# A change to a kernel

A Trainium2 kernel in raw Bass. Each change is traced through the code before it is run; then its result is given, and at the end why.

## The inputs

From the reference program:

~~~python
D_MODEL = 1024
BATCH = 1
SEQ = 256
DEPTH = 2
HEAD_DIM = 64
ATT_WIDTH = D_MODEL // 2
ATT_HEADS = ATT_WIDTH // HEAD_DIM
SG_WIDTH = D_MODEL // 4
SG_GROUPS = 4
SG_GROUP_DIM = SG_WIDTH // SG_GROUPS
CONV_WIDTH = D_MODEL // 4
MIX_WIDTH = ATT_WIDTH + SG_WIDTH + CONV_WIDTH
Q_OFF = 0
K_OFF = Q_OFF + ATT_WIDTH
V_OFF = K_OFF + ATT_WIDTH
SGU_OFF = V_OFF + ATT_WIDTH
SGV_OFF = SGU_OFF + SG_WIDTH
CA_OFF = SGV_OFF + SG_WIDTH
CG_OFF = CA_OFF + CONV_WIDTH
IN_COLS = CG_OFF + CONV_WIDTH
MOBA_BLOCK = 256
MOBA_TOPK = 3
Q_CHUNK = 128
SG_CHUNK = 128
CONV_TAPS = 31
ROPE_THETA = 10000.0
N_EXPERTS = 16
N_EXPERT_GROUPS = 4
EXPERTS_PER_GROUP = N_EXPERTS // N_EXPERT_GROUPS
TOP_K = 2
D_EXPERT = D_MODEL // 2
LN_EPS = 1e-5
NEG = -1e30
DEEPNORM_ALPHA = (2.0 * DEPTH) ** 0.25
DEEPNORM_BETA = (8.0 * DEPTH) ** -0.25
kernel_name = "hymba_moba_gmlp_conformer_grouped_moe"
_drawn_inputs = setup_inputs
def setup_inputs(seed: int = 0) -> dict:
    key = jax.random.key(seed)
    ks = jax.random.split(key, 24)
    f32 = jnp.float32
    nrm = lambda k, shape, sc: jax.random.normal(k, shape, f32) * sc
    gain = lambda k, shape: 1.0 + 0.02 * jax.random.normal(k, shape, f32)
    return {
        "x": jax.random.normal(ks[0], (BATCH, SEQ, D_MODEL), f32),
        "ln_in_g": gain(ks[1], (D_MODEL,)),
        "ln_in_b": nrm(ks[2], (D_MODEL,), 0.02),
        "w_in": nrm(ks[3], (DEPTH, D_MODEL, IN_COLS), D_MODEL ** -0.5),
        "w_out": nrm(ks[4], (DEPTH, MIX_WIDTH, D_MODEL), MIX_WIDTH ** -0.5 * DEEPNORM_BETA),
        "sg_ln_g": gain(ks[5], (DEPTH, SG_WIDTH)),
        "sg_ln_b": nrm(ks[6], (DEPTH, SG_WIDTH), 0.02),
        "sg_w": nrm(ks[7], (DEPTH, SG_GROUPS, SG_CHUNK, SG_CHUNK), SG_CHUNK ** -0.5),
        "sg_b": gain(ks[8], (DEPTH, SG_GROUPS, SG_CHUNK)),
        "conv_w": nrm(ks[9], (DEPTH, CONV_TAPS, CONV_WIDTH), CONV_TAPS ** -0.5),
        "conv_b": nrm(ks[10], (DEPTH, CONV_WIDTH), 0.02),
        "conv_ln_g": gain(ks[11], (DEPTH, CONV_WIDTH)),
        "conv_ln_b": nrm(ks[12], (DEPTH, CONV_WIDTH), 0.02),
        "ln_mix_g": gain(ks[13], (DEPTH, D_MODEL)),
        "ln_mix_b": nrm(ks[14], (DEPTH, D_MODEL), 0.02),
        "w_router": nrm(ks[15], (D_MODEL, N_EXPERTS), D_MODEL ** -0.5),
        "router_bias": nrm(ks[16], (N_EXPERTS,), 0.01),
        "w_gate": nrm(ks[17], (DEPTH, N_EXPERTS, D_MODEL, D_EXPERT), D_MODEL ** -0.5),
        "w_up": nrm(ks[18], (DEPTH, N_EXPERTS, D_MODEL, D_EXPERT), D_MODEL ** -0.5),
        "w_down": nrm(ks[19], (DEPTH, N_EXPERTS, D_EXPERT, D_MODEL), D_EXPERT ** -0.5 * DEEPNORM_BETA),
        "ln_ffn_g": gain(ks[20], (DEPTH, D_MODEL)),
        "ln_ffn_b": nrm(ks[21], (DEPTH, D_MODEL), 0.02),
    }
def setup_inputs(seed=0):
    import zlib
    import numpy as np
    out = dict(_drawn_inputs(seed))
    spreads = {}
    factors = {'sg_ln_g': 14.596,
     'sg_ln_b': 17.202,
     'sg_b': 4.627,
     'conv_b': 3.012,
     'conv_ln_g': 4.413,
     'conv_ln_b': 8.0}
    for name, (base, spread) in spreads.items():
        noise = np.random.default_rng([zlib.crc32(name.encode()), seed]).standard_normal(out[name].shape)
        drawn = base * np.exp(spread * noise) if base else spread * noise
        out[name] = __import__('jax').numpy.asarray(drawn.astype(out[name].dtype))
    for name, factor in factors.items():
        out[name] = (out[name] * factor).astype(out[name].dtype)
    return out
~~~

## The kernel

This version passes the check below. Parts that the changes do not touch are left out, as marked.

~~~python
import math
from contextlib import ExitStack
import numpy as np
import concourse.bass as bass
from concourse import mybir
ALU = mybir.AluOpType
ACT = mybir.ActivationFunctionType
AX_X = mybir.AxisListType.X
AX_XY = mybir.AxisListType.XY
F32 = mybir.dt.float32
BF16 = mybir.dt.bfloat16
I32 = mybir.dt.int32
F32R = mybir.dt.float32r
P = 128
SEQ = 256
TB = SEQ // P
D = 1024
KC = D // P
# ... lines 19 to 28 left out
EXPERTS = 16
EGROUPS = 4
PER_GROUP = EXPERTS // EGROUPS
DE = 512
FC = DE // P
PAIRS = EXPERTS // 2
SLOTS = 64
ROUNDS = SEQ // SLOTS
# ... lines 37 to 40 left out
BANK = 512
STRIP = 32
UNIT = 4096
RING = 9
MORE_RING = 8
SLABS = 5 + 2
PAIR_UNITS = 6
LAYER_UNITS = SLABS + PAIR_UNITS * PAIRS
SLAB_COLS = [2048, 0, 512, 1536, 1024]
GROUP = 4
# ... lines 51 to 57 stand in the diff
TR_ACT, TR_DVE = TURNED + 3, TURNED + 1
T_WRT = 0
T_COS = T_WRT + KC * STRIP
T_SIN, T_IOTA, T_TIE, T_ID, T_FOLD = T_COS + 64, T_COS + 128, T_COS + 192, T_COS + 208, T_COS + 336
COL_NORMS = 2 * DEPTH
T_COL = T_FOLD + EXPERTS
T_TAPS = T_COL + COL_NORMS * 2 * KC
T_SGB = T_TAPS + CB * (DEPTH * TAPS + DEPTH)
T_BIAS = T_SGB + DEPTH * GROUPS
T_COLS = T_BIAS + EXPERTS
# ... lines 68 to 74 left out
def small_table(ln_in_g, ln_in_b, conv_w, conv_b, sg_b, ln_mix_g, ln_mix_b, w_router, router_bias, ln_ffn_g, ln_ffn_b):
# ... lines 76 to 82 left out
    t[:, T_IOTA:T_IOTA + SLOTS] = 1 + np.arange(SLOTS)
    t[:, T_TIE:T_TIE + 16] = (np.arange(4)[None, :] < np.arange(4)[:, None]).reshape(-1)
# ... lines 85 to 87 left out
    t[:, T_WRT:T_COS].reshape(P, KC, STRIP)[:, :, 0:EXPERTS] = w_router.reshape(P, KC, EXPERTS)
    cols = t[:, T_COL:T_TAPS].reshape(P, COL_NORMS, 2, KC)
# ... lines 90 to 92 left out
    for n in range(COL_NORMS):
        for i in range(2):
            cols[:, n, i, :] = norms[n][i].reshape(P, KC)
    taps = t[:, T_TAPS:T_SGB].reshape(P, CB, DEPTH * TAPS + DEPTH)
    taps[:, :, 0:DEPTH * TAPS] = conv_w.reshape(DEPTH * TAPS, CB, P).transpose(2, 1, 0)
    taps[:, :, DEPTH * TAPS:] = conv_b.reshape(DEPTH, CB, P).transpose(2, 1, 0)
    t[:, T_SGB:T_BIAS] = sg_b.reshape(DEPTH * GROUPS, P).T
# ... lines 100 to 107 left out
def weight_units(w_in, w_out, w_gate, w_up, w_down):
    units = np.empty((DEPTH, LAYER_UNITS, P, UNIT), np.float32)
    for l in range(DEPTH):
        for i, col in enumerate(SLAB_COLS):
            slab = w_in[l].reshape(P, KC, -1)[:, :, col:col + BANK]
            if i == 0:
                slab = slab.reshape(P, KC, 2, CV)[:, :, ::-1, :].transpose(0, 2, 1, 3)
            units[l, i] = slab.reshape(P, UNIT)
        for i in range(2):
            units[l, 5 + i] = w_out[l].reshape(KC, P, D)[:, :, i * BANK:(i + 1) * BANK].transpose(1, 0, 2).reshape(P, UNIT)
# ... lines 118 to 125 stand in the diff
        def sb(name, shape, dt=F32):
            return ctx.enter_context(nc.sbuf_tensor(name, [P] + shape, dt))
        def sem(name):
            return ctx.enter_context(nc.semaphore(name))
        bank = [ctx.enter_context(nc.psum_tensor(f"bank{i}", [P, BANK], F32)) for i in range(8)]
        ring = sb("ring", [RING, UNIT])
        ring_at = nc.sbuf_base - 4 * RING * UNIT
        h = sb("h", [TB, D])
        acc = h
        mix = sb("mix", [TB, D])
        mix_at = nc.sbuf_base - 4 * TB * D
# ... lines 137 to 146 left out
        piece_area = sb("piece_area", [2 * TB * D - TB * 2 * SG])
# ... lines 148 to 150 left out
        ln_par = sb("ln_par", [2, D])
# ... lines 152 to 169 left out
        stats = sb("stats", [TB, 2, 6])
# ... lines 171 to 197 left out
        hidT = area_b[:, 1536:2048].rearrange("p (c s) -> p c s", c=FC)
        unread = area_b[:, 2464:2720]
        orders = area_b[:, 0:3 * P]
# ... lines 201 to 205 left out
        w_split = [nc.alloc_sbuf_tensor_at(f"w_split{i}", [P, 2, BANK], F32R,
# ... lines 207 to 212 left out
        in_hi = [nc.alloc_sbuf_tensor_at(f"in_hi{i}", [P, BANK], F32R, offset=at) for i, at in enumerate(in_hi_at)]
        in_slots = sorted({(l * LAYER_UNITS + 1 + n) % RING for l in range(DEPTH) for n in range(2)})
        in_lo = {at: nc.alloc_sbuf_tensor_at(f"in_lo{at}", [P, UNIT], F32R, offset=ring_at + 4 * UNIT * at) for at in in_slots}
# ... lines 216 to 218 left out
        n_hi = nc.alloc_sbuf_tensor_at("n_hi", [P, TB, D], F32R, offset=uv_at)
        n_lo = nc.alloc_sbuf_tensor_at("n_lo", [P, TB, D], F32R, offset=uv_at + 4 * TB * D)
        y_hi = nc.alloc_sbuf_tensor_at("y_hi", [P, D], F32R, offset=mix_at)
        y_lo = nc.alloc_sbuf_tensor_at("y_lo", [P, D], F32R, offset=mix_at + 4 * D)
        ident = loaded[:, T_ID:T_ID + P]
        iota = loaded[:, T_IOTA:T_IOTA + SLOTS]
# ... lines 225 to 233 left out
        used = sem("used")
# ... lines 235 to 282 left out
        w_rt_scaled = sem("w_rt_scaled")
        shift_pe = sem("shift_pe")
        shift_copied = sem("shift_copied")
        strips_pe = sem("strips_pe")
        strips_copied = sem("strips_copied")
        residual_ready = sem("residual_ready")
        router_pe = sem("router_pe")
        score_in = sem("score_in")
        router_exp = sem("router_exp")
        mask_ready = sem("mask_ready")
# ... lines 293 to 298 stand in the diff
        class Pass:
            def __init__(self, name, used_sem, landed_sems, unit0, used0, pair0, rounds):
                self.ring = RING if name == "main" else MORE_RING
                self.unit0 = unit0
                self.load0 = unit0
                self.used0 = used0
                self.pair0 = pair0
                self.main = name == "main"
                self.rounds = rounds
                self.used = used_sem
                self.landed = landed_sems
# ... lines 310 to 316 stand in the diff
            m = Pass("main", used, landed, l * LAYER_UNITS + SLABS, l * LAYER_UNITS + SLABS, l * PAIRS, 1)
            m.s = main_sems
            more_used = sem(f"more{l}_used")
            more_landed = [sem(f"more{l}_landed{i}") for i in range(MORE_RING)]
            o = Pass("more", more_used, more_landed, 0, MORE_RING, 0, ROUNDS - 1)
            o.s = moe_sems(f"more{l}")
            o.s["renumber"] = sem(f"more{l}_renumber")
            passes.append((m, o))
        def unit_at(n):
            return ring[:, n % RING, :]
# ... lines 327 to 332 left out
        def _(sp):
# ... lines 334 to 336 left out
            def load_ln_rows(i):
                sp.dma_start(ln_par[:, :, :].rearrange("p i n -> p (i n)"), bcast_row(ln_rows[i], 2 * D)).then_inc(par_in, 16)
            def load_slab(l, i, n):
                if n >= RING:
                    sp.wait_ge(used, n - RING + 1)
                src = units[l, i]
                if n == 0:
                    sp.dma_start(unit_at(n)[:, 0:UNIT // 2], src[:, 0:UNIT // 2]).then_inc(first_half_in, 16)
                    load_ln_rows(0)
                    sp.dma_start(unit_at(n)[:, UNIT // 2:], src[:, UNIT // 2:]).then_inc(landed[0], 16)
                else:
                    sp.dma_start(unit_at(n), src).then_inc(landed[n % RING], 16)
            def load_pairs(l, ps, pairs, rnd, it):
                for j in range(pairs):
                    for u in range(PAIR_UNITS):
                        k = PAIR_UNITS * j + u
                        turn = rnd * (ITERS * GROUP * PAIR_UNITS) + it * (GROUP * PAIR_UNITS)
                        if not ps.main or ps.used0 + k >= ps.ring:
                            sp.wait_ge(ps.used, turn + (ps.used0 + k - ps.ring + 1))
                        at = (ps.unit0 + k) % ps.ring
                        if ps.main:
                            src = units[l, SLABS + k]
                        else:
                            src = units[l, bass.ds(it * (GROUP * PAIR_UNITS) + (SLABS + k), 1)].rearrange("o p n -> p (o n)")
                        sp.dma_start(ring[:, at, :], src).then_inc(ps.landed[at], 16)
# ... lines 362 to 364 left out
            for l in range(DEPTH):
                main, more = passes[l]
# ... lines 367 to 372 left out
                load_pairs(l, main, PAIRS, 0, 0)
# ... lines 374 to 377 left out
                with sp.If(n > SLOTS):
                    sp.wait_ge(used, (l + 1) * LAYER_UNITS)
                    sp.sem_inc(more.used, MORE_RING)
# ... lines 381 to 383 left out
                    sp.wait_ge(more.used, MORE_RING + (ROUNDS - 1) * PAIRS * PAIR_UNITS)
            sp.wait_ge(result_ready, 1)
            sp.dma_start(out[0, 0:P, :], h[:, 0, :]).then_inc(out_done, 16)
            for n in range(2):
                half = slice(n * BANK, (n + 1) * BANK)
# ... lines 389 to 392 left out
        def _(pe):
# ... lines 394 to 397 left out
            def turn(src, b):
                for half in range(2):
                    dst = bank[2 * b + half]
                    for c in range(4):
                        mm = pe.transpose(dst[:, c * P:(c + 1) * P], src[:, b, 4 * half + c::KC], ident)
# ... lines 403 to 422 left out
            def block_slab(n, b, dst):
# ... lines 424 to 428 left out
                if b == TB - 1:
                    mm.then_inc(used, 1)
                return mm
            def product(l, i, b):
# ... lines 433 to 437 left out
                for k, (x, part) in enumerate(((x_hi, 0), (x_hi, 1), (x_lo, 0))):
                    mm = pe.matmul(bank[4 + 2 * b + n][:, :], x[:, k0, b * P:(b + 1) * P], w[:, part, :],
                                   start=k0 == 0 and k == 0, stop=k0 == KC - 1 and k == 2)
                    if k0 == KC - 1 and b == 0 and k == 0:
                        mm.then_inc(used, 1)
# ... lines 443 to 445 left out
            def in_product(l, i, b):
# ... lines 447 to 452 left out
                w_hi, w_lo = in_hi[i % IN_SPLITS][:, :], in_lo[(l * LAYER_UNITS + 1 + n) % RING][:, c * BANK:(c + 1) * BANK]
# ... lines 454 to 458 left out
                if b == TB - 1 and c == KC - 1:
                    mm.then_inc(used, 1)
            def rows_slab(n, banks):
                for b in range(TB):
                    block_slab(n, b, bank[banks[b]])
            def experts(l, ps, pairs, rnd, it):
                s = ps.s
                pairs_before = rnd * PAIRS + it * GROUP
                groups_before = rnd * ITERS + it
                def nth(name, j, k=1, per=1):
                    pe.wait_ge(s[name], pairs_before * per + ((ps.pair0 + j) * per + k))
                def nth_group(name, g, k, per):
                    pe.wait_ge(s[name], groups_before * per + ((ps.pair0 // GROUP + g) * per + k))
                def landed_unit(k):
                    at = (ps.unit0 + k) % ps.ring
                    turns = rnd * (ITERS * TURNS * 16) + it * (TURNS * 16)
                    pe.wait_ge(ps.landed[at], turns + 16 * ((ps.load0 + k) // ps.ring + 1))
                    return ring[:, at, :]
                def first_gather(part, chunks):
                    for b in range(TB):
                        nth_group("pick", 0, b + 1, TB)
                        pe.wait_ge(n_hi_ready if part is n_hi else n_lo_ready, TB * l + b + 1)
                        for c in chunks:
                            mm = pe.matmul(bank[GATHER_BANKS[c]][:, :], part[:, b, c::KC], pick[:, b, :],
                                           start=b == 0 and part is n_hi, stop=b == TB - 1 and part is n_lo)
                            if b == TB - 1 and part is n_lo:
                                mm.then_inc(s["gathered"], 1)
                def gather(g, chunks):
                    for c in chunks:
                        if c >= 2:
                            nth_group("xe", g, c - 1, KC)
                        elif c == 0 and g:
                            nth("back", GROUP * g - 1)
                            nth("slot_gate", GROUP * g - 1)
                        for b in range(TB):
                            if c == 0:
                                nth_group("pick", g, b + 1, TB)
                            for part in (n_hi, n_lo):
                                mm = pe.matmul(bank[c % 2][:, :], part[:, b, c::KC], pick[:, b, :],
                                               start=b == 0 and part is n_hi, stop=b == TB - 1 and part is n_lo)
                        mm.then_inc(s["gathered"], 1)
                def turn_pick(j):
                    nth("pick_w", j)
                    for b in range(TB):
                        mm = pe.transpose(bank[j % 2][:, b * P:(b + 1) * P], pick_w[:, b, :], ident)
                    mm.then_inc(s["pick_t"], 1)
                def gate_up(j):
                    g, at = j // GROUP, (j % GROUP) * P
                    for u in range(4):
                        if ps.main and j == 0 and u:
# ... lines 509 to 514 left out
                        w = landed_unit(PAIR_UNITS * j + u).rearrange("p (c m e n) -> p c m e n", c=2, m=2, e=2)
                        for c, m in (((0, 0), (0, 1), (1, 0), (1, 1)) if u < 3 else ((0, 0), (1, 0), (0, 1), (1, 1))):
# ... lines 517 to 519 left out
                            for e in range(2):
                                mm = pe.matmul(bank[2 + m][e * SLOTS:(e + 1) * SLOTS, :],
                                               xe[:, k, at + e * SLOTS:at + (e + 1) * SLOTS], w[:, c, m, e, :],
                                               start=k == 0, stop=k == KC - 1)
                            if k == KC - 1 and m == 0:
                                mm.then_inc(s["gate_done"], 1)
                        mm.then_inc(ps.used, 1)
                def turn_hid(j):
                    nth("hid", j)
                    for c in range(FC):
                        mm = pe.transpose(bank[2][:, c * P:(c + 1) * P], hid[:, c::FC], ident)
# ... lines 531 to 549 stand in the diff
                        if k == 0:
                            nth("back", j)
                        if b == 0:
# ... lines 553 to 564 stand in the diff
                    first_gather(n_hi, range(4))
                    first_gather(n_lo, (0, 1))
                else:
                    gather(0, range(0, 4))
                for j in range(pairs):
                    if ps.main and j == pairs - 1:
                        pe.wait_ge(routed, l + 1)
                        fullest_here = pe.value_load(fullest[0:1, l:l + 1], min_val=0, max_val=SEQ)
                    gate_up(j)
                    if j == 0:
                        turn_pick(0)
                        turn_hid(0)
                    else:
                        combine(j - 1, (0, 1))
                        turn_hid(j)
                        combine(j - 1, (2, 3))
                        turn_pick(j)
# ... lines 582 to 588 stand in the diff
                    with pe.Fori(0, ITERS) as it:
                        experts(l, passes[l][1], GROUP, rnd, it)
            def layer(l):
                u0 = l * LAYER_UNITS
                for b in range(TB):
                    pe.wait_ge(norm_ready, 2 * TB * l + b + 1)
                    turn(normal, b)
                w = unit_at(u0).rearrange("p (h c n) -> p h c n", h=2, c=KC)
                for k in (2, 3, 0, 1):
                    if l == 0 and k == 2:
# ... lines 599 to 607 left out
                mm.then_inc(used, 1)
# ... lines 609 to 613 left out
                for b in range(TB):
                    for cb in range(CB):
                        mm = pe.transpose(bank[4][:, b * CV + cb * P:b * CV + (cb + 1) * P],
                                          conv[:, cb, b * P:(b + 1) * P], ident)
# ... lines 618 to 621 left out
                for b in range(TB):
                    for i in range(2):
                        for hp in range(HEADS // 2):
                            mm = pe.transpose(bank[2 * i + b][:, hp * P:(hp + 1) * P],
                                              qk_rows[:, b, i * ATT + hp * P:i * ATT + (hp + 1) * P], ident)
# ... lines 627 to 663 left out
                for g in range(6):
                    pe.wait_ge(prob_ready, 3 * l + g // 2 + 1)
                    for i in range(4):
                        src = prob0[:, 4 * g + i, :] if g < 2 else prob1[:, 2 * g - 4 + i // 2, (i % 2) * P:(i % 2 + 1) * P]
                        mm = pe.transpose(bank[(g + 6) % 8][:, i * P:(i + 1) * P], src, ident)
# ... lines 669 to 672 left out
                for b in range(TB):
                    if b == 1:
                        pe.wait_ge(probT_act, 3 * l + 1)
                    for i in range(4):
                        mm = pe.transpose(bank[5 + 2 * b][:, i * P:(i + 1) * P], mix[:, b, ATT + i * P:ATT + (i + 1) * P], ident)
# ... lines 678 to 722 left out
                keep_clock(2, KEEP_ROUTER)
# ... lines 724 to 731 left out
                keep_clock(7, KEEP_SLOTS)
                main = passes[l][0]
                pe.wait_ge(n_hi_ready, TB * (l + 1))
                return experts(l, main, PAIRS, 0, 0)
            def layers_from(l):
                n = layer(l)
                if l == DEPTH - 1:
                    with pe.If(n > SLOTS):
                        more_rounds(l)
                    return
                with pe.If(n <= SLOTS):
                    keep_clock(5, KEEP_TURN)
# ... lines 744 to 748 left out
            keep_clock(5, KEEP_START)
# ... lines 750 to 752 left out
        def _(act):
            def next_params(i, free_after):
                act.wait_ge(h_ready, free_after)
                act.dma_start(ln_par[:, :, :].rearrange("p i n -> p (i n)"), bcast_row(ln_rows[i], 2 * D)).then_inc(par_in, 16)
# ... lines 757 to 764 left out
            def in_x_high(l):
                for b in range(TB):
                    act.wait_ge(tr_dve, TR_DVE * l + 4 * (b + 1))
                    act.wait_ge(tr_act, TR_ACT * l + 4 * (b + 1))
                    act.activation(xi_hi[:, :, b * P:(b + 1) * P], xT[:, :, b * P:(b + 1) * P], ACT.Copy)\
                       .then_inc(xi_hi_ready, 1)
            def in_w_high(l, i):
# ... lines 772 to 776 left out
                act.activation(in_hi[i % IN_SPLITS][:, :], unit_at(n)[:, i % KC * BANK:(i % KC + 1) * BANK], ACT.Copy)\
                   .then_inc(in_hi_ready, 1)
            def w_high(l, i):
# ... lines 780 to 785 left out
                act.activation(w_split[i % SPLITS][:, 0, :], unit_at(n)[:, c * BANK:(c + 1) * BANK], ACT.Copy)\
                   .then_inc(w_hi_ready, 1)
            def half_turned(l, b, half):
                act.wait_ge(tr_pe, 4 * (3 * l + 2) + 2 * b + half + 1)
                act.activation(xT[:, 4 * half:4 * half + 4, b * P:(b + 1) * P],
                               bank[2 * b + half][:, :].rearrange("p (c t) -> p c t", c=4), ACT.Copy).then_inc(tr_act, 1)
            def strips_out(l, b):
                act.wait_ge(strips_pe, TB * l + b + 1)
                act.activation(part_logits[:, b, :], bank[4 + 2 * b][:, 0:P], ACT.Copy).then_inc(strips_copied, 1)
            def x_high(l):
                for half in range(2):
                    for b in range(TB):
                        act.wait_ge(tr_pe, 4 * (3 * l + 1) + TB * half + b + 1)
                        act.activation(x_hi[:, 4 * half:4 * half + 4, b * P:(b + 1) * P],
                                       bank[(5 + 2 * b, b)[half]][:, :].rearrange("p (c t) -> p c t", c=4), ACT.Copy)\
                           .then_inc(x_hi_ready, 1)
            def normal_high(l, b):
                act.wait_ge(norm_ready, 2 * TB * l + TB + b + 1)
                act.activation(n_hi[:, b, :], normal[:, b, :], ACT.Copy).then_inc(n_hi_ready, 1)
            def experts(l, ps, pairs, rnd, it):
                s = ps.s
                pairs_before = rnd * PAIRS + it * GROUP
                groups_before = rnd * ITERS + it
                units_before = pairs_before * PAIR_UNITS
                def nth(name, j, k=1, per=1):
                    act.wait_ge(s[name], pairs_before * per + ((ps.pair0 + j) * per + k))
                def tokens(g):
                    for c in range(KC):
                        act.wait_ge(s["gathered"], groups_before * KC + ((ps.pair0 // GROUP + g) * KC + c + 1))
                        at = GATHER_BANKS[c] if ps.main and g == 0 and c < 4 else c % 2
                        act.activation(xe[:, c, :], bank[at][:, :], ACT.Identity,
                                       scale=col_par[:, 2 * l + 1, 0, c:c + 1], bias=col_par[:, 2 * l + 1, 1, c:c + 1])\
                           .then_inc(s["xe"], 1)
                for j in range(pairs):
                    if j % GROUP == 0:
                        tokens(j // GROUP)
                    nth("gate_done", j)
                    act.activation(silu, bank[2][:, :], ACT.Silu).then_inc(s["silu"], 1)
                    nth("pick_t", j)
                    act.activation(unread, bank[j % 2][:, 0:SEQ], ACT.Copy, accum_out=slot_gate[:, j % 2:j % 2 + 1])\
                       .then_inc(s["slot_gate"], 1)
                    nth("slot_gate", j)
# ... lines 828 to 837 stand in the diff
            act.wait_ge(table_in, 16)
            for l in range(DEPTH):
                scaled_columns(3 * l, 2 * l, [(0, 0), (1, 0)])
                in_x_high(l)
                for i in range(IN_SPLITS):
                    in_w_high(l, i)
                act.wait_ge(used, l * LAYER_UNITS + 1)
                act.activation(conv_sig, bank[5][:, :].rearrange("p (c t) -> p c t", c=CB), ACT.Sigmoid)\
                   .then_inc(sig_ready, 1)
                for i in range(IN_SPLITS, IN_CHUNKS):
# ... lines 848 to 853 left out
                act.wait_ge(used, l * LAYER_UNITS + 4)
# ... lines 855 to 857 left out
                act.activation(v_rows[:, 0, :], bank[5][:, :], ACT.Copy).then_inc(v_ready, 1)
                for b in range(TB):
                    for i in range(2):
                        act.wait_ge(qkT_pe, 4 * l + 2 * b + i + 1)
                        act.activation(qkT[:, i, :, b * P:(b + 1) * P],
                                       bank[2 * i + b][:, :].rearrange("p (c t) -> p c t", c=4), ACT.Copy)\
                           .then_inc(qkT_act, 1)
                act.wait_ge(conv_ln_done, TB * (l + 1))
                act.activation(mix[:, :, ATT + SG:D], mix[:, :, ATT + SG:D], ACT.Silu).then_inc(conv_out, 1)
# ... lines 867 to 876 left out
                act.wait_ge(used, l * LAYER_UNITS + 5)
                act.activation(v_rows[:, 1, :], bank[5][:, :], ACT.Copy).then_inc(v_ready, 1)
                for g in (1, 3, 5):
                    act.wait_ge(probT_pe, 6 * l + g + 1)
                    act.activation(probT[:, g, :], bank[(g + 6) % 8][:, :], ACT.Copy).then_inc(probT_act, 1)
# ... lines 882 to 890 left out
                if l == 0:
                    act.wait_ge(shift_pe, 1)
                    act.activation(strip_sums[:, :, :], bank[5][:, 0:2 * DEPTH].rearrange("p (l i) -> p l i", l=DEPTH),
                                   ACT.Copy).then_inc(shift_copied, 1)
                half_turned(l, 1, 0)
                strips_out(l, 0)
                strips_out(l, 1)
                if l == 0:
                    act.wait_ge(shift_pe, 2)
                    act.activation(router_rows[:, :, :, :],
                                   bank[7][:, 0:2 * DEPTH * EXPERTS].rearrange("p (l i e) -> p l i e", l=DEPTH, i=2),
                                   ACT.Copy).then_inc(shift_copied, 1)
                act.wait_ge(score_in, TB * (l + 1))
                act.activation(rt_e[:, :, :], rt_e[:, :, :], ACT.Exp).then_inc(router_exp, 1)
                normal_high(l, 0)
# ... lines 906 to 911 stand in the diff
                    with act.Fori(0, ROUNDS - 1) as rnd:
                        with act.Fori(0, ITERS) as it:
                            experts(l, more, GROUP, rnd, it)
        @block.gpsimd
        def _(pool):
            norms = [0]
            def inverse_deviations(n):
                for _ in range(n):
                    i = norms[0]
                    norms[0] += 1
# ... lines 922 to 929 left out
            def gain_and_shift(b, first):
# ... lines 931 to 935 left out
                pool.tensor_tensor(h[:, b, :], h[:, b, :], ln_par[:, 1, :], ALU.add).then_inc(h_ready, 1)
# ... lines 937 to 943 left out
            def rotate(l, i):
                for b in range(TB):
# ... lines 946 to 950 left out
                    pool.tensor_tensor(o[:, :, 1, :], a[:, :, 1, :], s[:, :, 0, :], ALU.add).then_inc(rot_done, 1)
            for l in range(DEPTH):
# ... lines 953 to 972 left out
                for b in range(TB):
                    pool.wait_ge(h_ready, 2 * TB * l + TB + b + 1)
                    pool.tensor_scalar(acc[:, b, :], h[:, b, :], ALPHA, 1.0, ALU.mult, ALU.mult).then_inc(acc_init, 1)
# ... lines 976 to 980 left out
        def _(dve):
# ... lines 982 to 987 left out
            def norm_stats(src, b, width):
                parts = max(1, width // BANK)
                w = width // parts
                for k in range(parts):
                    ins = dve.bn_stats(stats[:, b, k, :], src[:, k * w:(k + 1) * w])
                step(ins)
                return norm_variance(b, parts)
            def norm_variance(b, parts):
                i = norms[0]
                norms[0] += 1
                step(dve.bn_aggr(mv[:, b, :], stats[:, b, 0:parts, :]))
                dve.tensor_scalar(var_eps[:, i:i + 1], mv[:, b, 1:2], EPS, None, ALU.add).then_inc(ln_var, 1)
                return i
            def norm_apply(i, src, dst, b, gain, shift, signal):
# ... lines 1002 to 1004 left out
                dve.scalar_tensor_tensor(out=dst, in0=dst, scalar=rstd[:, i:i + 1], in1=shift,
                                         op0=ALU.mult, op1=ALU.add).then_inc(signal, 1)
# ... lines 1007 to 1018 left out
            def scaled_columns(stage, norm):
                for b in range(TB):
                    dve.wait_ge(tr_pe, 4 * stage + 2 * b + 2)
                    for c in range(4):
                        dve.tensor_scalar(xT[:, 4 + c, b * P:(b + 1) * P], bank[2 * b + 1][:, c * P:(c + 1) * P],
                                          col_par[:, norm, 0, 4 + c:5 + c], col_par[:, norm, 1, 4 + c:5 + c],
                                          ALU.mult, ALU.add).then_inc(tr_dve, 1)
# ... lines 1026 to 1033 left out
            def in_w_low(l, i):
                dve.wait_ge(in_hi_ready, IN_CHUNKS * l + i + 1)
                at, cols = (l * LAYER_UNITS + 1 + i // KC) % RING, slice(i % KC * BANK, (i % KC + 1) * BANK)
                dve.tensor_tensor(in_lo[at][:, cols], ring[:, at, cols], in_hi[i % IN_SPLITS][:, :].bitcast(F32),
                                  ALU.subtract).then_inc(in_lo_ready, 1)
            def w_low(l, i):
                dve.wait_ge(w_hi_ready, 2 * KC * l + i + 1)
                w, c = w_split[i % SPLITS], OUT_CHUNKS[i % KC]
                dve.tensor_tensor(w[:, 1, :], unit_at(l * LAYER_UNITS + 5 + i // KC)[:, c * BANK:(c + 1) * BANK],
# ... lines 1043 to 1058 left out
            def residual(l, b, n):
                half = h[:, b, n * BANK:(n + 1) * BANK]
                dve.scalar_tensor_tensor(out=half, in0=half, scalar=ALPHA, in1=bank[4 + 2 * b + n][:, :],
                                         op0=ALU.mult, op1=ALU.add).then_inc(residual_ready, 1)
                dve.wait_ge(residual_ready, 2 * TB * l + TB * n + b + 1)
                return dve.bn_stats(stats[:, b, n, :], half)
# ... lines 1065 to 1073 left out
            def routing(l):
# ... lines 1075 to 1080 left out
                step(dve.tensor_scalar(ex, ex, 1.0, None, ALU.add))
                step(dve.reciprocal(sc, ex))
                step(dve.tensor_tensor(biased[:, :, :], score[:, :, :],
                                       r_bias[:, :].unsqueeze(1).to_broadcast([P, TB, EXPERTS]), ALU.add))
                def ranks(v, n, m, dst):
# ... lines 1086 to 1093 left out
                    step(dve.tensor_reduce(dst.rearrange("p g j -> p (g j)"), both, AX_XY, ALU.add))
# ... lines 1095 to 1097 left out
                step(dve.tensor_reduce(gsum[:, 0, :], ex.rearrange("p (g j) -> p g j", j=PER_GROUP), AX_X, ALU.add))
# ... lines 1099 to 1105 left out
                for b in range(TB):
                    ins = dve.scalar_tensor_tensor(out=slot[:, b, :], in0=bank[5][:, b * 16:(b + 1) * 16], scalar=1.0,
                                                   in1=mask_row[:, b, :], op0=ALU.add, op1=ALU.mult)
                step(ins)
            def gates(l):
# ... lines 1111 to 1114 left out
                step(dve.tensor_reduce(wsum[:, 0, :], rank[:, :, :], AX_X, ALU.add))
# ... lines 1116 to 1132 left out
            def experts(l, ps, pairs, rnd, it):
                s = ps.s
                pairs_before = rnd * PAIRS + it * GROUP
                groups_before = rnd * ITERS + it
                units_before = pairs_before * PAIR_UNITS
                def nth(name, j, k=1, per=1):
                    dve.wait_ge(s[name], pairs_before * per + ((ps.pair0 + j) * per + k))
                def picks(g):
                    if ps.rounds > 1:
                        dve.wait_ge(s["renumber"], rnd + 1)
                    for b in range(TB):
                        nums = slot[:, b, bass.ds(it * (2 * GROUP) + 2 * GROUP * g, 2 * GROUP)]
                        dve.tensor_tensor(pick[:, b, :].rearrange("p (e s) -> p e s", s=SLOTS),
                                          iota.unsqueeze(1).to_broadcast([P, 2 * GROUP, SLOTS]),
                                          nums.unsqueeze(2).to_broadcast([P, 2 * GROUP, SLOTS]), ALU.is_equal)\
                           .then_inc(s["pick"], 1)
                def weighted_picks(j):
                    g, at = j // GROUP, (j % GROUP) * P
                    dve.wait_ge(s["pick"], groups_before * TB + ((ps.pair0 // GROUP + g) * TB + TB))
                    wts = gate[:, :, bass.ds(it * (2 * GROUP) + 2 * j, 2)]
                    dve.tensor_tensor(pick_w.rearrange("p b (e s) -> p b e s", e=2),
                                      pick[:, :, at:at + P].bitcast(F32).rearrange("p b (e s) -> p b e s", e=2),
                                      wts.unsqueeze(3).to_broadcast([P, TB, 2, SLOTS]), ALU.mult).then_inc(s["pick_w"], 1)
                def add_back(j, parts):
# ... lines 1157 to 1169 stand in the diff
                    normal_low(l, 0)
                    normal_low(l, 1)
                    gates(l)
                weighted_picks(0)
                fullest_here = dve.value_load(fullest[0:1, l:l + 1], min_val=0, max_val=SEQ) if ps.main else None
                for j in range(pairs):
                    nth("silu", j)
                    dve.wait_ge(ps.used, units_before + (ps.used0 + PAIR_UNITS * j + 4))
                    dve.tensor_tensor(hid, silu, bank[3][:, :], ALU.mult).then_inc(s["hid"], 1)
                    if ps.main and j == 1:
                        dve.wait_ge(acc_init, TB * (l + 1))
                    if j:
                        add_back(j - 1, (0, 1))
                    nth("hid_t", j)
                    dve.tensor_copy(hidT, bank[2][:, :].rearrange("p (c s) -> p c s", c=FC)).then_inc(s["hidT"], 1)
                    if j:
                        add_back(j - 1, (2, 3))
                    nth("slot_gate", j)
                    dve.tensor_scalar(back[:, :, :], bank[j % 2][:, 0:SEQ].rearrange("p (b t) -> p b t", b=TB), 0.0, None,
                                      ALU.is_gt).then_inc(s["back"], 1)
                    if j + 1 < pairs:
                        if (j + 1) % GROUP == 0:
                            picks((j + 1) // GROUP)
                        weighted_picks(j + 1)
                    for n in range(2):
                        nth("y_hi", j, n + 1, 2)
                        half = slice(n * BANK, (n + 1) * BANK)
                        dve.scalar_tensor_tensor(out=y_lo[:, half], in0=bank[5 + n][:, :],
# ... lines 1198 to 1211 stand in the diff
                        sum_stats(pairs - 1, parts)
                    dve.wait_ge(s["stats"], 4 * (rnd * ITERS + it + 1))
                return fullest_here
            x_norm = []
            for b in range(TB):
                dve.wait_ge(x_in[b], 16)
                x_norm.append(norm_stats(h[:, b, :], b, D))
            for b in range(TB):
                norm_center(x_norm[b], h[:, b, :], b)
            dve.wait_ge(table_in, 16)
            for l in range(DEPTH):
# ... lines 1223 to 1231 left out
                for k in range(TAPS):
                    for cb in range(CB):
# ... lines 1234 to 1236 left out
                        if k == 0:
                            ins = dve.tensor_scalar(conv[:, cb, :], src, tap,
                                                    tapsT[:, cb, DEPTH * TAPS + l:DEPTH * TAPS + l + 1], ALU.mult, ALU.add)
                        else:
                            dve.wait_ge(conv_step, CB * TAPS * l + n - 1)
                            ins = dve.scalar_tensor_tensor(out=conv[:, cb, :], in0=src, scalar=tap,
                                                           in1=conv[:, cb, :], op0=ALU.mult, op1=ALU.add)
# ... lines 1244 to 1246 left out
                if l == 0:
                    dve.wait_ge(small_in, 16)
                    dve.tensor_copy(before_bf[:, :], orders[:, 0:P]).then_inc(casts, 1)
                    dve.tensor_copy(ident_bf[:, :], ident).then_inc(casts, 1)
                    dve.tensor_copy(mask_bf[:, :], orders[:, P:3 * P]).then_inc(casts, 1)
                    dve.wait_ge(casts, 3)
                dve.wait_ge(used, l * LAYER_UNITS + 3)
# ... lines 1254 to 1257 left out
                layer_norms(lambda b: bank[4][:, b * CV:(b + 1) * CV], lambda b: mix[:, b, ATT + SG:D],
# ... lines 1259 to 1276 left out
                for b in range(TB):
                    for g in range(GROUPS):
                        ins = dve.scalar_tensor_tensor(
# ... lines 1280 to 1282 left out
                            in1=uv[:, b, g * HD:(g + 1) * HD], op0=ALU.add, op1=ALU.mult)
# ... lines 1284 to 1300 left out
                norm_center(i0, h[:, 0, :], 0)
                dve.wait_ge(chunk_used, 2 * KC * (l + 1))
                step(residual(l, 1, 1))
                i1 = norm_variance(1, 2)
                half_turned(l, 1)
                norm_center(i1, h[:, 1, :], 1)
                if l == 0:
                    dve.wait_ge(shift_copied, 2)
                router_scores(l, 0, i0)
                router_scores(l, 1, i1)
                routing(l)
# ... lines 1312 to 1317 stand in the diff
                        with dve.Fori(0, ITERS) as it:
# ... lines 1319 to 1324 stand in the diff
                else:
                    dve.wait_ge(par_in, 16 * (2 * l + 3))
                    norm_apply(norm[0], acc[:, 0, :], h[:, 0, :], 0, ln_par[:, 0, :], ln_par[:, 1, :], result_ready)
                    step(dve.scalar_tensor_tensor(out=h[:, 1, :], in0=acc[:, 1, :], scalar=mv[:, 1, 0:1], in1=ln_par[:, 0, :],
                                                  op0=ALU.subtract, op1=ALU.mult))
                    dve.wait_ge(ln_rstd, norm[1] + 1)
                    for n in range(2):
                        half = slice(n * BANK, (n + 1) * BANK)
                        dve.scalar_tensor_tensor(out=h[:, 1, half], in0=h[:, 1, half], scalar=rstd[:, norm[1]:norm[1] + 1],
                                                 in1=ln_par[:, 1, half], op0=ALU.mult, op1=ALU.add).then_inc(result_ready, 1)
def layouts(x, ln_in_g, ln_in_b, w_in, w_out, sg_ln_g, sg_ln_b, sg_w, sg_b, conv_w, conv_b, conv_ln_g, conv_ln_b,
            ln_mix_g, ln_mix_b, w_router, router_bias, w_gate, w_up, w_down, ln_ffn_g, ln_ffn_b):
# ... lines 1337 to 1339 left out
    return {
        "x": x,
        "units": weight_units(w_in, w_out, w_gate, w_up, w_down),
# ... lines 1343 to 1345 left out
        "ln_rows": np.concatenate(rows).reshape(1 + 2 * DEPTH, 2 * D),
        "branch_rows": np.stack((sg_ln_g, sg_ln_b, conv_ln_g, conv_ln_b), axis=1).reshape(DEPTH, 4 * SG),
        "sgw_cols": sg_w.transpose(0, 3, 1, 2).reshape(DEPTH, P, GROUPS * P),
    }
def kernel(**inputs):
# ... lines 1351 to 1358 left out
    args.append(nc.dram_tensor("out_0", (1, SEQ, D), F32, kind="ExternalOutput").ap())
# ... lines 1360 to 1362 left out
~~~

## The check

Each version is built for the chip and then run in the instruction-level simulator with its race detector on. The run must end, and the outputs must be finite and agree with the reference within bounds. A version can fail by a data race, a semaphore race, a deadlock, NaN or inf, wrong values, a read of memory that it has not written, or a refusal by the build. The simulator fills memory that was never written with NaN and refuses most reads of bytes that still belong to an earlier tile. The race detector takes semaphore waits and drains, with what follows from them, as order. Queue order serves between TensorE's matmuls and transposes, except in the row-tile case below; on another engine it does not order a compute instruction's write after an earlier compute instruction's read, whatever the distance. It also counts as data races, when nothing orders them, two engines on one PSUM bank and 32-partition quadrant, reads included; two matmuls from different row tiles of one tiling mode into one bank and quadrant; and two Pool instructions in which different Q7 cores both read or both write the same 16 partitions, the cores being counted from each operand's start partition. A wait on an engine's compute instruction covers its earlier compute instructions. Most reads of SBUF or PSUM bytes last written under another tensor's name are refused, padding included.

## Change 1, to the kernel above

~~~diff
--- before.py
+++ after.py
@@ -51,7 +51,7 @@
 TURNS = GROUP * PAIR_UNITS // MORE_RING
 ITERS = PAIRS // GROUP
 assert GROUP * PAIR_UNITS % MORE_RING == 0
-KEEP_START, KEEP_ROUTER, KEEP_SLOTS, KEEP_TURN = 18, 18, 6, 18
+KEEP_START, KEEP_ROUTER, KEEP_SLOTS, KEEP_TURN = 18, 18, 6, 12
 GATHER_BANKS = (0, 1, 4, 6)
 COMB_BANKS, LAST_COMB_BANKS = (7, 4, 7, 4), (7, 4, 2, 3)
 TURNED = 4 * TB
@@ -118,8 +118,8 @@
         pairs = units[l, SLABS:].reshape(PAIRS, PAIR_UNITS, P, UNIT)
         gate_up = np.stack((w_gate[l], w_up[l])).reshape(2, PAIRS, 2, P, 4, 2, DE)
         pairs[:, 0:4] = gate_up.transpose(1, 4, 3, 5, 0, 2, 6).reshape(PAIRS, 4, P, UNIT)
-        down = w_down[l].reshape(PAIRS, 2, P, 2, 2, D)
-        pairs[:, 4:6] = down.transpose(0, 3, 2, 4, 1, 5).reshape(PAIRS, 2, P, UNIT)
+        down = w_down[l].reshape(PAIRS, 2, P, FC, 2, BANK)
+        pairs[:, 4:6] = down.transpose(0, 4, 2, 3, 1, 5).reshape(PAIRS, 2, P, UNIT)
     return units
 def trunk(nc, x, units, small_cols, order_cols, ln_rows, branch_rows, sgw_cols, out):
     with ExitStack() as ctx:
@@ -293,6 +293,7 @@
         before_pe = sem("before_pe")
         routed = sem("routed")
         acc_init = sem("acc_init")
+        rows_kept = sem("rows_kept")
         n_hi_ready = sem("n_hi_ready")
         n_lo_ready = sem("n_lo_ready")
         dve_step = sem("dve_step")
@@ -310,7 +311,7 @@
         def moe_sems(name):
             return {k: sem(f"{name}_{k}") for k in (
                 "pick", "pick_w", "gathered", "xe", "pick_t", "back", "slot_gate", "silu", "hid", "hid_t", "hidT",
-                "gate_done", "down_half", "y_hi", "y_lo", "comb", "added", "stats")}
+                "gate_done", "y_hi", "y_lo", "comb", "added", "stats")}
         main_sems = moe_sems("moe")
         passes = []
         for l in range(DEPTH):
@@ -531,19 +532,21 @@
                     mm.then_inc(s["hid_t"], 1)
                 def down(j):
                     nth("hidT", j)
-                    for u in range(2):
-                        w = landed_unit(PAIR_UNITS * j + 4 + u).rearrange("p (c e n) -> p c e n", c=2, e=2)
-                        for n in range(2):
-                            for c in range(2):
-                                for e in range(2):
-                                    k = 2 * u + c
-                                    mm = pe.matmul(bank[5 + n][e * SLOTS:(e + 1) * SLOTS, :],
-                                                   hidT[:, k, e * SLOTS:(e + 1) * SLOTS],
-                                                   w[:, c, e, n * BANK:(n + 1) * BANK],
-                                                   start=k == 0, stop=k == FC - 1)
-                            if u == 1 and n == 0:
-                                mm.then_inc(s["down_half"], 1)
+                    for n in range(2):
+                        w = landed_unit(PAIR_UNITS * j + 4 + n).rearrange("p (k e n) -> p k e n", k=FC, e=2)
+                        for k in range(FC):
+                            if ps.main and j == pairs - 1 and n == 1 and k == 2:
+                                combine(j, (0, 1))
+                            for e in range(2):
+                                mm = pe.matmul(bank[5 + n][e * SLOTS:(e + 1) * SLOTS, :], hidT[:, k, e * SLOTS:(e + 1) * SLOTS],
+                                               w[:, k, e, :], start=k == 0, stop=k == FC - 1)
                         mm.then_inc(ps.used, 1)
+                def added(j, k):
+                    nth("added", j, k - (2 * l if ps.main else 0), 4)
+                def add_rows(j):
+                    added(j - 1, 4)
+                    for b in range(TB):
+                        pe.matmul(bank[LAST_COMB_BANKS[2 + b]][:, :], ident, acc[:, b, BANK:D], start=True, stop=False)
                 def combine(j, parts):
                     for k in parts:
                         n, b = k // 2, k % 2
@@ -553,12 +556,13 @@
                             nth("y_lo", j, n + 1, 2)
                         banks = LAST_COMB_BANKS if ps.main and j == pairs - 1 else COMB_BANKS
                         if banks[k] == COMB_BANKS[k] and k >= 2:
-                            nth("added", j, k - 1, 4)
+                            added(j, k - 1)
                         elif k < 2 and j:
-                            nth("added", j - 1, k + 3, 4)
+                            added(j - 1, k + 3)
+                        rows_in_bank = ps.main and j == pairs - 1 and n == 1
                         for part in (y_hi, y_lo):
                             mm = pe.matmul(bank[banks[k]][:, :], back[:, b, :], part[:, n * BANK:(n + 1) * BANK],
-                                           start=part is y_hi, stop=part is y_lo)
+                                           start=part is y_hi and not rows_in_bank, stop=part is y_lo)
                         mm.then_inc(s["comb"], 1)
                 fullest_here = None
                 if ps.main:
@@ -582,7 +586,11 @@
                     down(j)
                     if (j + 1) % GROUP == 0 and j + 1 < pairs:
                         gather((j + 1) // GROUP, range(0, 4))
-                combine(pairs - 1, range(4))
+                if ps.main:
+                    add_rows(pairs - 1)
+                    combine(pairs - 1, (2, 3))
+                else:
+                    combine(pairs - 1, range(4))
                 return fullest_here
             def more_rounds(l):
                 with pe.Fori(0, ROUNDS - 1) as rnd:
@@ -828,10 +836,7 @@
                     if ps.main and j == 0:
                         act.wait_ge(h_ready, 2 * TB * (l + 1))
                     for n in range(2):
-                        if n == 0:
-                            nth("down_half", j)
-                        else:
-                            act.wait_ge(ps.used, units_before + (ps.used0 + PAIR_UNITS * (j + 1)))
+                        act.wait_ge(ps.used, units_before + (ps.used0 + PAIR_UNITS * j + 5 + n))
                         act.activation(y_hi[:, n * BANK:(n + 1) * BANK], bank[5 + n][:, :], ACT.Copy,
                                        scale=slot_gate[:, j % 2:j % 2 + 1]).then_inc(s["y_hi"], 1)
             act.preload_act_table(ACT.Identity)
@@ -906,6 +911,9 @@
                 normal_high(l, 1)
                 main, more = passes[l]
                 experts(l, main, PAIRS, 0, 0)
+                for b in range(TB):
+                    act.wait_ge(main.s["stats"], 4 * l + 3 + b)
+                    act.activation(acc[:, b, BANK:D], bank[LAST_COMB_BANKS[2 + b]][:, :], ACT.Copy).then_inc(rows_kept, 1)
                 act.wait_ge(routed, l + 1)
                 n = act.value_load(fullest[0:1, l:l + 1], min_val=0, max_val=SEQ)
                 with act.If(n > SLOTS):
@@ -1157,13 +1165,12 @@
                     for k in parts:
                         n, b = k // 2, k % 2
                         nth("comb", j, k + 1, 4)
-                        banks = LAST_COMB_BANKS if ps.main and j == pairs - 1 else COMB_BANKS
                         a = acc[:, b, n * BANK:(n + 1) * BANK]
-                        dve.tensor_tensor(a, a, bank[banks[k]][:, :], ALU.add).then_inc(s["added"], 1)
+                        dve.tensor_tensor(a, a, bank[COMB_BANKS[k]][:, :], ALU.add).then_inc(s["added"], 1)
                 def sum_stats(j, parts):
                     for k in parts:
                         n, b = k // 2, k % 2
-                        nth("added", j, k + 1, 4)
+                        nth("added", j, k + 1 - (2 * l if ps.main else 0), 4)
                         dve.bn_stats(stats[:, b, n, :], acc[:, b, n * BANK:(n + 1) * BANK]).then_inc(s["stats"], 1)
                 picks(0)
                 if ps.main:
@@ -1198,14 +1205,12 @@
                                                  scalar=slot_gate[:, j % 2:j % 2 + 1], in1=y_hi[:, half].bitcast(F32),
                                                  op0=ALU.mult, op1=ALU.subtract).then_inc(s["y_lo"], 1)
                         if ps.main and j == pairs - 1 and n == 0:
-                            add_back(j, (0,))
+                            add_back(j, (0, 1))
+                            sum_stats(j, (0, 1))
                 if ps.main:
-                    add_back(pairs - 1, (1,))
-                    sum_stats(pairs - 1, (0,))
-                    add_back(pairs - 1, (2,))
-                    sum_stats(pairs - 1, (1, 2))
-                    add_back(pairs - 1, (3,))
-                    sum_stats(pairs - 1, (3,))
+                    for b in range(TB):
+                        nth("comb", pairs - 1, 3 + b, 4)
+                        dve.bn_stats(stats[:, b, 1, :], bank[LAST_COMB_BANKS[2 + b]][:, :]).then_inc(s["stats"], 1)
                 else:
                     for parts in ((0, 1), (2, 3)):
                         add_back(pairs - 1, parts)
@@ -1312,6 +1317,7 @@
                 main, more = passes[l]
                 n = experts(l, main, PAIRS, 0, 0)
                 with dve.If(n > SLOTS):
+                    dve.wait_ge(rows_kept, TB * (l + 1))
                     with dve.Fori(0, ROUNDS - 1) as rnd:
                         dve.tensor_scalar(slot[:, :, :], slot[:, :, :], -float(SLOTS), None, ALU.add)\
                            .then_inc(more.s["renumber"], 1)
@@ -1319,6 +1325,7 @@
                             experts(l, more, GROUP, rnd, it)
                 dve.wait_ge(main.s["stats"], 4 * (l + 1))
                 norm = [norm_variance(b, 2) for b in range(TB)]
+                dve.wait_ge(rows_kept, TB * (l + 1))
                 if l < DEPTH - 1:
                     for b in range(TB):
                         norm_center(norm[b], acc[:, b, :], b)
~~~

### Trace

**1. The hunks in order.**
- `KEEP_TURN` goes from 18 to 12, which sets the number of `keep_clock(5, ...)` matmuls.
- `weight_units`: units 4 and 5 of a pair are split by output half instead of by hidden index.
- New semaphore `rows_kept`. `down_half` leaves `moe_sems`.
- PE `down`: n is now outermost, and in the last main pair `combine(j, (0, 1))` runs inside n=1 before k=2. `added` corrects counts by 2·l. `add_rows` writes banks 2 and 3 from `acc`.
- PE `combine`: `start` is dropped for the last main pair's n=1. The tail becomes `add_rows` plus `combine(.., (2, 3))`.
- ACT: the `y_hi` waits use `ps.used`. After main `experts`, banks 2 and 3 are copied into `acc[:, b, 512:1024]`.
- DVE: `add_back` always uses `COMB_BANKS`. The last pair adds only parts 0 and 1, and `bn_stats` reads banks 2 and 3. Two waits on `rows_kept` are added.

**2. Is the down layout consistent?** `w_down[l]` is (16, 512, 1024). The reshape to (8, 2, 128, 4, 2, 512) gives hidden index 4p+k and column 512n+c. The transpose (0,4,2,3,1,5) gives [pair, n, p, k, e, col], and 4·2·512 = 4096 = `UNIT`. The kernel reads unit 4+n as `"p (k e n)"` with k=4, e=2. `hid[:, c::FC]` puts hidden index 4p+c in `hidT` chunk c, so the operands match.

**3. Used counts and unit release.** `mm.then_inc(ps.used, 1)` sits in the n body, so each down unit gives one increment: pair counts 1 to 4 come from `gate_up`, 5 after n=0 and 6 after n=1. In main l=0, `used0`=7, so at j=0 ACT waits for 12 and 13, and at j=7 for 54 and 55 = `LAYER_UNITS`. For l=1, j=7 they are 109 and 110. In the more pass `used0`=8, seeded by `sp.sem_inc`, and `units_before` supplies the turns. Unit 4 is no longer read after count 5. The `mm` that increments in the last pair is `down`'s own local, since `combine` has its own.

**4. What went with `down_half`?** It signalled that bank 5 was complete. Bank 5 now completes at n=0, which count 5 marks. It also ordered ACT's overwrite of `y_hi` after `combine(j-1)`. PE issues `combine(j-1, (2, 3))` before `down(j)`, and the Trainium skill on TensorE says matmuls complete in program order, so count 5 covers those reads. `y_lo` follows through `y_hi`.

**5. Can the nested combine deadlock?** At j=7, n=1, k=2, PE waits on `back`, `y_hi` 1 and `y_lo` 1 of the pair. `back` needs `slot_gate`, hence `pick_t`, issued in `turn_pick(7)` before `down(7)`. DVE also needs `comb` of pair 6, all issued before `down(7)`. ACT's `y_hi` half 0 needs count 5, already issued. DVE's `y_lo` half 0 needs only that. Then DVE's `add_back(7, (0, 1))` waits for the two nested combs, and PE goes on to k=2, 3, count 6, ACT's half 1 and DVE's half 1. No cycle forms.

**6. Does the nested combine break bank 6's open sum?** It writes banks 7 and 4 with `start`. In the Trainium skill's PSUM page `first_mm` clears only the bank containing the output, so bank 6 keeps its bits. Bank 7's earlier reader (pair 6, k=2) is covered by `added(6, 3)`, and bank 4's by `added(6, 4)`.

**7. `added` arithmetic.** Layer 0 gives 7·4+2 = 30. In l=1, pair j's kth add is 30+4j+k, and the wait is (8+j)·4+k−2, the same number. At l=1, j=7, `sum_stats` waits for 59 and 60, after 30+28 = 58 earlier adds. Both PE and DVE use the correction; the more pass, with its own semaphores and four adds per pair, uses none. `comb` still rises four per pair, in order 0, 1, 2, 3, so `add_back` and the new `nth("comb", pairs - 1, 3 + b, 4)` count correctly.

**8. `add_rows`: bytes, banks, legality.** It waits for all four adds of pair 6, so `acc[:, b, 512:1024]` is final; the Pool's `acc_init` is before these through DVE's wait at j=1. Last-pair DVE adds touch columns 0 to 511 only. Bank 2 was last read by ACT's `silu` and DVE's `hidT` copy, bank 3 by DVE's `hid`; `turn_hid` and `down` wait on `hid` and `hidT`, and `hid` itself follows `silu`. Both operands are fp32 in SBUF, 128 partitions, 512 output columns: one bank. `acc` is `h`, so the name is the same. `start=True` sets the bits over each full bank.

**9. Does the later combine accumulate?** For k=2 and 3, `rows_in_bank` is true, so `y_hi` runs with `start=False` on banks 2 and 3, nothing having cleared those bits between. The result is old rows plus `y_hi` and `y_lo` products, the same sum as before. An identity product in fp32 changes at most rounding; mixing fp32 and float32r happens between instructions, not within one.

**10. Statistics and bank conflicts.** DVE reads bank 2 after comb 3 while PE may write bank 3; it then reads bank 3 after comb 4. `stats` gets 2+1+1 increments. ACT waits for 4l+3 for bank 2 and 4l+4 for bank 3, so DVE has finished each bank. DVE on bank 3 beside ACT on bank 2 is separate banks. VectorE may read fp32 PSUM, and 512 columns fill the statistics slot `[b, 1]` as before.

**11. ACT's write of `acc`.** Its predecessors are DVE's pair-6 adds and PE's `add_rows` reads. Both precede `comb`, then `stats`, then ACT. Readers: DVE waits for `rows_kept` 2(l+1) before `norm_center` or the final `norm_apply`. For the first half, `sum_stats` waits on `added`, so DVE's own writes are complete. Later Pool rewriting of `h` is partly unprinted, yet the new normalisation it depends on comes after this wait.

**12. Who reuses banks 2 and 3 too early?** On the short path `keep_clock(5, 12)` uses bank 5, whose readers ended before `combine(7, (2, 3))`. Its operands are in unprinted lines. The next `turn` puts b=1 into banks 2 and 3 after `norm_ready`, which follows `rows_kept`. On the overflow path, PE's first gather waits for the more pass's `pick`; DVE signals that only after `dve.wait_ge(rows_kept, TB * (l + 1))`. `gate_up` on bank 2 follows. The more pass's `acc` updates follow the same wait, and ACT does its copies before its own `If`, so both branches progress.

**13. More pass.** There `rows_in_bank` is false and `combine(pairs - 1, range(4))` stays, with banks 7, 4, 7, 4; k=2 and 3 wait for adds 1 and 2 of the same pair. DVE's `COMB_BANKS[k]` agrees, and main k<2 uses 7 and 4 in either tuple.

**14. Weighing.** No fault remains. The riskiest new access is ACT's copy of banks 2 and 3 into `acc` against PE's next use of the banks and DVE's reads. ACT's `stats` waits and the `rows_kept` waits ahead of `norm_center` and ahead of the more rounds close it. Residual doubt lies in unprinted users of `added` or `keep_clock` operands. The forecast is that it passes.

Verdict before the run: it passes the check (chance of passing: 88 in 100).

### Result

The version passed the check. It also gave the right result on a Trainium2 chip.

## Why change 1 passed

A near version failed with a data race:

~~~text
PsumBankConflict: PSUM bank conflict (core 0): Activation READ(bank2) and the earlier DVE READ(bank2) both use PSUM bank 2, partitions 0-31, and nothing orders them: the earlier instruction is DVE instruction #306 and engine Activation is only synchronized with DVE instructions through #305.
Prior Instruction I-7782 : DVE BNStats wait:S[moe_comb]>=31 out=[dt.float32@stats_set+6:[[24, 128], [1, 6]]] in=[dt.float32@bank2_set:[[512, 128], [1, 512]]]  update:S[moe_stats]++1
[cut]
~~~

From that version to this one:

~~~diff
--- before.py
+++ after.py
@@ -913,5 +913,5 @@
                 experts(l, main, PAIRS, 0, 0)
                 for b in range(TB):
-                    act.wait_ge(main.s["comb"], 4 * PAIRS * l + 4 * PAIRS - TB + b + 1)
+                    act.wait_ge(main.s["stats"], 4 * l + 3 + b)
                     act.activation(acc[:, b, BANK:D], bank[LAST_COMB_BANKS[2 + b]][:, :], ACT.Copy).then_inc(rows_kept, 1)
                 act.wait_ge(routed, l + 1)
@@ -1317,6 +1317,6 @@
                 main, more = passes[l]
                 n = experts(l, main, PAIRS, 0, 0)
-                dve.wait_ge(rows_kept, TB * (l + 1))
                 with dve.If(n > SLOTS):
+                    dve.wait_ge(rows_kept, TB * (l + 1))
                     with dve.Fori(0, ROUNDS - 1) as rnd:
                         dve.tensor_scalar(slot[:, :, :], slot[:, :, :], -float(SLOTS), None, ALU.add)\
@@ -1326,4 +1326,5 @@
                 dve.wait_ge(main.s["stats"], 4 * (l + 1))
                 norm = [norm_variance(b, 2) for b in range(TB)]
+                dve.wait_ge(rows_kept, TB * (l + 1))
                 if l < DEPTH - 1:
                     for b in range(TB):
~~~

The riskiest point is the pair of readers of banks 2 and 3 after the last main `combine`. DVE runs `dve.bn_stats(stats[:, b, 1, :], bank[LAST_COMB_BANKS[2 + b]][:, :])` once `comb` reaches 31 and 32 in layer 0, and ACT copies the same banks into `acc`.

The near version made ACT wait for `comb` at 4·8·l + 32 − 2 + b + 1, which is also 31 and 32 there. Both readers then left on one PE signal. The message names the DVE BNStats on bank 2, waiting on `moe_comb` for 31, and the ACT read of bank 2, with ACT synchronized one DVE instruction short.

Here ACT waits on `act.wait_ge(main.s["stats"], 4 * l + 3 + b)`. Parts 0 and 1 give two `stats` increments, the bank 2 read gives the third and the bank 3 read the fourth, so each copy follows the DVE read of its bank. `comb` is covered through DVE's own wait.

The deciding rule is that two engines may not touch one PSUM bank and quadrant unordered, reads included. It stands in the Trainium skill's PSUM page, which reports the collision on silicon for ScalarE read with VectorE read, and in the message. The near version on a chip: not run.

The ACT rewrite of `acc` is closed separately by `dve.wait_ge(rows_kept, TB * (l + 1))`, before both later uses.

The trace in hindsight. The forecast was right. Step 10 decided it: `stats` gets 2+1+1 increments, and ACT waits for 4l+3 and 4l+4, after DVE's read of each bank. The near version's message confirms that this was the place at risk. The recounts hold: used counts 12, 13, 54, 55, 109 and 110; layer 0's 30 adds; waits 59 and 60 in layer 1.

Step 12 rested on left-out lines for `keep_clock` and for what raises `norm_ready`, and step 11 on partly unprinted Pool code. The pass and the chip result settle those doubts for the path that ran; whether the overflow rounds ran is not shown.

To carry over. When a change makes a second engine read a PSUM bank that another engine also reads after the same matmul, check that something orders one reader after the other, such as a wait on the increment of the other's read or of a later compute instruction of that engine, and not only a wait on the matmul's semaphore, and count that increment bank by bank.
